# A change to a kernel

A Trainium2 kernel in raw Bass. Each change is traced through the code before it is run; then its result is given, and at the end why.

## The inputs

From the reference program:

~~~python
D_MODEL = 1024
BATCH = 1
SEQ = 256
DEPTH = 4
N_MIXERS = 3
EXPAND = 2
D_INNER = EXPAND * D_MODEL
CONF_KERNEL = 31
SHORT_KERNEL = 3
FOX_HEADS = 16
FOX_HEAD_DIM = D_INNER // FOX_HEADS
Q_BLOCK = 128
NORM_EPS = 1e-6
N_A = (DEPTH + 2) // 3
N_B = (DEPTH + 1) // 3
N_C = DEPTH // 3
DEPTH_2 = 1
HEAD_DIM = 64
REL_BUCKETS = 32
REL_MAX_DIST = 2048
A_HEADS = 8
A_IDX_HEADS = 4
A_IDX_DIM = 64
A_TOPK_MAX = 256
B_HEADS = 8
B_KV_HEADS = 2
B_GROUP = B_HEADS // B_KV_HEADS
B_CMP_LEN = 32
B_CMP_STRIDE = 16
B_SEL_LEN = 64
B_SEL_TOPK_MAX = 16
B_WINDOW = 512
B_Q_BLOCK = 64
C_GROUPS = ((128, 1), (512, 4), (2048, 16))
C_HEADS_PER_GROUP = 4
C_HEADS = C_HEADS_PER_GROUP * len(C_GROUPS)
C_PAD = 2048
REL_HEADS = A_HEADS + B_HEADS + C_HEADS
D_FF = ((8 * D_MODEL + 3 * 256 - 1) // (3 * 256)) * 256
IN_TOTAL = sum(IN_SIZES)
_gather_rows = jax.vmap(lambda a, i: a[i])
_drawn_inputs = setup_inputs
def setup_inputs(seed=0):
    out = dict(first_inputs(seed))
    for name, value in second_inputs(seed + 1).items():
        if name != "x":
            out[name + "_2"] = value
    return out
def setup_inputs(seed=0):
    import zlib
    import numpy as np
    out = dict(_drawn_inputs(seed))
    spreads = {}
    factors = {'a_conv_b': 3.17,
     'a_ln_b': 5.69,
     'b_q_norm': 3.242,
     'b_k_norm': 3.532,
     'qk_norm_g_2': 2.785}
    for name, (base, spread) in spreads.items():
        noise = np.random.default_rng([zlib.crc32(name.encode()), seed]).standard_normal(out[name].shape)
        drawn = base * np.exp(spread * noise) if base else spread * noise
        out[name] = jnp.asarray(drawn.astype(out[name].dtype))
    for name, factor in factors.items():
        out[name] = (out[name] * factor).astype(out[name].dtype)
    return out
~~~

## The kernel

This version passes the check below. Parts that the changes do not touch are left out, as marked.

~~~python
from contextlib import ExitStack
import numpy as np
import concourse.bass as bass
from concourse import mybir
F32 = mybir.dt.float32
F32R = mybir.dt.float32r
ALU = mybir.AluOpType
ACT = mybir.ActivationFunctionType
AX = mybir.AxisListType.X
P = 128
S = 256
TB = S // P
D = 1024
KD = D // P
E = 2048
KE = E // P
# ... lines 17 to 20 left out
TAPS_POOL = TAPS - TAPS_DVE
SHORT = 3
FH = 16
FD = E // FH
# ... lines 25 to 27 left out
NCMP = (S - 32) // 16 + 1
# ... lines 29 to 34 left out
HALVES = 4
HALF = KD * P
UNIT = KD * 2 * P
TABLE = 384
COPIES = 16
ROWS_APART = P // COPIES
HEADS2 = A_H + B_H + C_H
C_ID, C_ONE, C_B64, C_E1, C_E2 = 0, 128, 256, 384, 384 + 31
C_MASK = C_E2 + 62
C_CMP = C_MASK + S
C_END = C_CMP + 2 * NCMP
# ... lines 46 to 51 left out
def constants():
# ... lines 53 to 61 left out
    for tb in range(TB):
        end = 16 * np.arange(NCMP)[None, :] + 31
# ... lines 64 to 78 left out
def program(nc, t, out):
    ctx = ExitStack()
    with ctx:
        place = [(nc.sbuf_base + 31) // 32 * 32]
        def sb(name, cols, rows=P, dt=F32):
# ... lines 84 to 86 left out
        def over(name, at, tiles):
            return nc.alloc_sbuf_tensor_at(name, [P, tiles * S], F32R, offset=at)[:, :].rearrange("p (k t) -> p k t", t=S)
        def sem(name):
            return ctx.enter_context(nc.semaphore(name))
        cst = sb("cst", C_END)
        ident = cst[:, C_ID:C_ID + P]
        ones = cst[:, C_ONE:C_ONE + P]
        blk64 = cst[:, C_B64:C_B64 + P]
        xT = sb("xT", KD * S)[:, :].rearrange("p (k t) -> p k t", t=S)
# ... lines 96 to 101 stand in the diff
        whi = sb("whi", HALVES * HALF, dt=F32R)
        wlo = sb("wlo", HALVES * HALF, dt=F32R)
        at_wide = place[0]
        wide = sb("wide", 38 * S)
        yb = wide[:, 0:KE * S].rearrange("p (k t) -> p k t", t=S)
        zb = wide[:, KE * S:38 * S].rearrange("p (k t) -> p k t", t=S)
        T = wide[:, 0:HEADS2 * S].rearrange("p (h s) -> p h s", s=S)
        oT = wide[:, HEADS2 * S:38 * S].rearrange("p (k t) -> p k t", t=S)
        at_qk = place[0]
        qk = sb("qk", 16 * 2 * S)[:, :].rearrange("p (g a t) -> p g a t", a=2, t=S)
        qk_tiles = qk.rearrange("p g a t -> p (g a) t")
        at_vb = place[0]
        vb_flat = sb("vb", TB * E)
        vb = vb_flat[:, :].rearrange("p (b n) -> p b n", b=TB)
        y_hi = over("y_hi", at_wide, KE)
# ... lines 117 to 122 stand in the diff
            if i < 20:
                return wide[:, (8 + i) * S:(10 + i) * S].rearrange("p (k t) -> p k t", t=S)
            return qk_tiles[:, i - 4:i - 2, :]
        cols = sb("cols", 88 + 96 + 48)
        convw = sb("convw", 2 * TAPS * KE)
        taps = convw[:, :].rearrange("p (j k c) -> p j k c", j=2, k=TAPS)
        small = sb("small", 256)
        s_r = over("s_r", place[0], 18).rearrange("p k t -> p (k t)")
        scratch = sb("scratch", 4608)
# ... lines 132 to 143 left out
        PT = scratch[:, 2304:2304 + 6 * 384].rearrange("p (r w) -> p r w", w=384)
        bank = [ctx.enter_context(nc.psum_tensor(f"bank{i}", [P, 512], F32)) for i in range(8)]
# ... lines 146 to 151 left out
        FQ, FK, QK2, POS, ROWB, ROWC = 48, 49, 50, 56, 88, 88 + 96
        def short_w(k, c):
            return cols[:, ROWC + k * KE + c:ROWC + k * KE + c + 1]
        eps = small[:, 0:1]
        gq = small[:, 1:6]
# ... lines 157 to 166 left out
        half_done = sem("half_done")
# ... lines 168 to 172 left out
        y_split = sem("y_split")
# ... lines 174 to 187 left out
        std_done = sem("std_done")
# ... lines 189 to 193 left out
        def wait(eng, s, value):
            if value > 0:
                eng.wait_ge(s, value)
        def chain(dve, ins):
            steps[0] += 1
            ins.then_inc(step, 1)
            dve.wait_ge(step, steps[0])
        units = []
        def unit_in(w, segments, dve=False, plain=False):
            parts, at = [], 0
            for c0, n in segments:
                parts.append((KD, at, n, w[:, c0:c0 + n].rearrange("(k p) n -> p k n", p=P)))
                at += n
            units.append((at, parts))
            cut(len(units) - 1, True, dve, plain)
            return len(units) - 1
        def unit_out(w, k0, nk, d, dve=True):
            src = w[k0 * P:(k0 + nk) * P, d * P:(d + 1) * P].rearrange("(k p) n -> p k n", p=P)
# ... lines 212 to 217 stand in the diff
            return ring[:, at:at + nk * w].rearrange("p (k n) -> p k n", n=w)
        halves = []
# ... lines 220 to 233 stand in the diff
                if not plain:
                    splits.append(len(halves) - 1)
                n_hi.append(len(splits))
        def hs(u):
            return range(first_half[u], first_half[u + 1] if u + 1 < len(first_half) else len(halves))
        def last(u):
            return hs(u)[-1]
        def is_split(h):
            return n_hi[h] > (n_hi[h - 1] if h else 0)
        def ahead(u):
            q = n_hi[last(u)] - is_split(last(u)) + HALVES - 1
            plain = [v for v in range(u, len(units)) if not is_split(last(v))][:1]
            hs_ = [h for h in splits[:q + 1] if not plain or halves[h][0] < plain[0] + RING]
            return hs_[-1] if hs_ else -1
        def piece(buf, h):
            _, _, k, n, _ = halves[h]
            n = P if n == FH else n
            at = ((n_hi[h] - 1) % HALVES) * HALF
            return buf[:, at:at + k * n].rearrange("p (k n) -> p k n", n=n)
        def landed(eng, u):
            before = sum(len(units[v][1]) for v in range(u % RING, u + 1, RING))
            eng.wait_ge(unit_loaded[u % RING], 16 * before)
        def n_dve(h):
            return sum(halves[i][4] for i in splits[:n_hi[h]])
        def split_ready(pe, h):
            pe.wait_ge(hi_done, n_hi[h])
            if halves[h][4]:
                pe.wait_ge(lo_dve, n_dve(h))
            else:
                pe.wait_ge(lo_pool, n_hi[h] - n_dve(h))
        hi_at, dve_at, pool_at = [0], [0], [0]
        def hi_to(act, h_last):
            while hi_at[0] <= min(h_last, len(halves) - 1):
                h = hi_at[0]
                hi_at[0] += 1
                if not is_split(h):
                    continue
                u, src, k, n, _ = halves[h]
                landed(act, u)
                q = n_hi[h] - 1
                if q >= HALVES:
                    act.wait_ge(half_done, splits[q - HALVES] + 1)
                nc.scalar.copy(piece(whi, h)[:, :, 0:n], src).then_inc(hi_done, 1)
        def lo_to(eng, engine, at, mine, done, h_last):
            while at[0] <= min(h_last, len(halves) - 1):
                h = at[0]
                u, src, k, n, dve = halves[h]
                if is_split(h) and dve == mine:
                    eng.wait_ge(hi_done, n_hi[h])
                    engine.tensor_tensor(piece(wlo, h)[:, :, 0:n], src, piece(whi, h)[:, :, 0:n].bitcast(F32),
                                         ALU.subtract).then_inc(done, 1)
                at[0] += 1
        def lo_dve_to(dve, h_last):
            lo_to(dve, nc.vector, dve_at, True, lo_dve, h_last)
# ... lines 288 to 290 left out
        def group(free):
            groups.append(free)
            return len(groups) - 1
        def take_bank(pe, g):
            if g >= 2:
                wait(pe, *groups[g - 2])
            return bank[g % 2]
        NPH = 6
# ... lines 299 to 316 left out
        def plan_conf(ph, j):
# ... lines 318 to 320 left out
            def z_group(i):
                n["z"].append((group((sz_done, j * 8 + i + 1)), unit_in(w, [(2 * E + i * 2 * P, 2 * P)], True)))
            for c in range(KE):
                n["vg"].append((group((u_done, j * KE + c + 1)), unit_in(w, [(c * P, P), (E + c * P, P)], plain=True)))
                if c % 4 == 3:
                    z_group(c // 4)
            for i in range(4, 8):
                z_group(i)
# ... lines 329 to 355 stand in the diff
        def plan_short(ph):
            w = t["c_w_in"][0]
            n = {"ph": ph, "uc": [], "bz": []}
            for c in range(KE):
                n["uc"].append((group((c_cu, c + 1)), unit_in(w, [(c * P, P), (2 * E + c * P, P)], True)))
                n["bz"].append((group((y_raw, 32 + c + 1)), unit_in(w, [(E + c * P, P), (3 * E + c * P, P)], True)))
            n["out"] = plan_out(t["c_w_out"][0], KE)
# ... lines 363 to 397 left out
        def plan_ffn(ph):
            w = t["w_ffn_in_2"][0]
            n = {"ph": ph}
            n["gu"] = [(group((y_raw, 64 + i + 1)), unit_in(w, [(i * P, P), (FF + i * P, P)], True)) for i in range(KF)]
            n["out"] = plan_out_ffn(ph, t["w_ffn_out_2"][0], KF, KF // 2)
            return n
        conf0 = plan_conf(0, 0)
        fox = plan_fox(1)
        short = plan_short(2)
        conf1 = plan_conf(3, 1)
# ... lines 408 to 414 stand in the diff
        def rms_act(act, ph):
# ... lines 416 to 429 stand in the diff
            for g in range(0 if ph == 0 else 3, 4):
                rms_sum(pe, ph, g)
        def rms_dve(dve, ph):
            dve.wait_ge(std_done, ph + 1)
            nc.vector.reciprocal(rr[:, 0:S], std[:, 0:S]).then_inc(rr_done, 1)
            dve.wait_ge(rr_done, ph + 1)
            def low(g):
                dve.wait_ge(xh_done, 4 * ph + g + 1)
                nc.vector.tensor_tensor(xl[:, 2 * g:2 * g + 2, :], sqb[:, 2 * g:2 * g + 2, :],
                                        xh[:, 2 * g:2 * g + 2, :].bitcast(F32), ALU.subtract).then_inc(xn_done, 1)
            for k in range(KD):
                nc.vector.scalar_tensor_tensor(sqb[:, k, :], xT[:, k, :], norm_g(GAIN[ph], k), rr[:, 0:S],
                                               ALU.mult, ALU.mult).then_inc(xr_done, 1)
# ... lines 443 to 445 left out
        def products(out, pairs):
            n = len(pairs)
            for i, ((lh, ll), (rh, rl)) in enumerate(pairs):
                nc.tensor.matmul(out, lh, rh, start=(i == 0), stop=False)
                nc.tensor.matmul(out, lh, rl, start=False, stop=False)
                mm = nc.tensor.matmul(out, ll, rh, start=False, stop=(i == n - 1))
            return mm
        def proj_T(pe, g, u, first=False, ph=0):
            b = take_bank(pe, g)
            for a, h in enumerate(hs(u)):
                o = b[:, a * S:(a + 1) * S]
                if is_split(h):
                    split_ready(pe, h)
                    wh, wl = piece(whi, h), piece(wlo, h)
                else:
                    landed(pe, u)
                for k in range(KD):
                    if first and a == 0:
                        pe.wait_ge(xn_done, 4 * ph + k // 2 + 1)
                    if not is_split(h):
                        mm = nc.tensor.matmul(o, halves[h][1][:, k, :], sqb[:, k, :], start=(k == 0), stop=(k == KD - 1))
                        continue
                    nc.tensor.matmul(o, wh[:, k, :], xh[:, k, :], start=(k == 0), stop=False)
                    nc.tensor.matmul(o, wh[:, k, :], xl[:, k, :], start=False, stop=False)
                    mm = nc.tensor.matmul(o, wl[:, k, :], xh[:, k, :], start=False, stop=(k == KD - 1))
                mm.then_inc(half_done, 1)
        def proj_N(pe, g, u):
            b = take_bank(pe, g)
            landed(pe, u)
            w = units[u][0]
            for tb in range(TB):
                for k in range(KD):
# ... lines 478 to 501 stand in the diff
                b = take_bank(pe, g)
                hh = [h for u in us for h in hs(u)]
                k0 = 0
                for h in hh:
                    split_ready(pe, h)
                    wh, wl = piece(whi, h), piece(wlo, h)
                    a, kk = divmod(k0, nk)
                    o = b[:, a * S:(a + 1) * S]
                    for k in range(halves[h][2]):
                        if kk + k not in seen:
                            seen.add(kk + k)
                            pe.wait_ge(ready, base + kk + k + 1)
                        nc.tensor.matmul(o, wh[:, k, :], hi[:, kk + k, :], start=(kk + k == 0), stop=False)
                        nc.tensor.matmul(o, wh[:, k, :], lo[:, kk + k, :], start=False, stop=False)
                        mm = nc.tensor.matmul(o, wl[:, k, :], hi[:, kk + k, :], start=False, stop=(kk + k == nk - 1))
                    k0 += halves[h][2]
                    mm.then_inc(half_done, 1)
        def group_done(eng, u):
            eng.wait_ge(half_done, last(u) + 1)
        def act_ahead(act, u):
            hi_to(act, ahead(u))
        def dve_ahead(dve, u):
            lo_dve_to(dve, ahead(u))
        def out_act(act, n):
            end = n["out"][-1][0]
            for kb, g, u in n["out"]:
                if kb == end and g >= 1:
                    rms_square(act, n["ph"] + 1, g - 1)
                act_ahead(act, u)
        def out_dve(dve, n):
            end = n["out"][-1][0]
            for kb, g, u in n["out"]:
# ... lines 534 to 540 stand in the diff
                act_ahead(act, us[-1])
        def out_dve_ffn(dve, n):
            for i, (g, us) in enumerate(n["out"]):
                dve_ahead(dve, us[-1])
                group_done(dve, us[-1])
                nc.vector.tensor_tensor(xT[:, 2 * i:2 * i + 2, :], bank[g % 2][:, :].rearrange("p (a t) -> p a t", t=S),
                                        xT[:, 2 * i:2 * i + 2, :], ALU.add).then_inc(x_done, 1)
        yr = sb("yr", 3 * S)[:, :].rearrange("p (r t) -> p r t", t=S)
        def y_slot(eng, m):
            wait(eng, y_split, m - 2)
            return yr[:, m % 3, :]
        def y_high(act, m, dst):
            act.wait_ge(y_raw, m + 1)
            nc.scalar.copy(dst, yr[:, m % 3, :]).then_inc(y_hid, 1)
        def y_low(dve, m, hi, dst):
            dve.wait_ge(y_hid, m + 1)
            nc.vector.tensor_tensor(dst, yr[:, m % 3, :], hi.bitcast(F32), ALU.subtract).then_inc(y_split, 1)
        for n_, y0 in ((conf0, 0), (fox, 16), (short, 32), (conf1, 48), (ffn, 64)):
# ... lines 559 to 561 left out
        def conf_z(act, n, i):
# ... lines 563 to 565 left out
            nc.scalar.activation(zb[:, 2 * i:2 * i + 2, :], bank[g % 2][:, :].rearrange("p (a t) -> p a t", t=S),
                                 ACT.Silu).then_inc(sz_done, 1)
        def conf_act(act, n):
# ... lines 569 to 579 left out
            def square(c):
                act.wait_ge(conv_done, j * KE + c + 1)
                wait(act, sqm_done, j * KE + c - 3)
                nc.scalar.activation(sq4[:, c % 4, :], yb[:, c, :], ACT.Square).then_inc(sqd_done, 1)
            sigmoid(0)
            for c in range(KE):
                act.wait_ge(u_done, j * KE + c + 1)
                for i in range(TAPS_POOL):
# ... lines 588 to 594 left out
                    src = up[:, c % 3, k:k + S]
# ... lines 596 to 659 left out
                nc.gpsimd.tensor_tensor(y_slot(pool, n["y0"] + c), yb[:, c, :], zb[:, c, :], ALU.mult).then_inc(y_raw, 1)
            lo_pool_to(pool, last(n["out"][-1][2]))
        def conf_dve(dve, n):
# ... lines 663 to 681 left out
            for c in range(KE + 1):
                if c < KE:
# ... lines 684 to 686 left out
                    for k in range(TAPS_DVE):
# ... lines 688 to 693 left out
                        if prev[a] is None and a == 1 and c >= 3:
                            ins = nc.vector.scalar_tensor_tensor(to[:, a, :], src, w, shift, ALU.mult, ALU.add)
                        elif prev[a] is None:
                            ins = nc.vector.tensor_scalar(to[:, a, :], src, w, None, ALU.mult)
                        else:
                            dve.wait_ge(step, prev[a])
                            ins = nc.vector.scalar_tensor_tensor(to[:, a, :], src, w, to[:, a, :], ALU.mult, ALU.add)
# ... lines 701 to 790 left out
        def qk_pe(pe, A, j, ready=None):
# ... lines 792 to 812 left out
                    nc.vector.tensor_tensor_reduce(Lb[:, p % 6, c0:c1], bank[2 + p % 2][:, c0:c1], part["bias"](tb), 1.0,
                                                   -3.0e38, ALU.add, ALU.max, mstat[:, r, 3 * tb + i:3 * tb + i + 1])\
# ... lines 815 to 853 left out
        def tr_pe(pe, A, j):
            for i, part in enumerate(A.jobs[j]["parts"]):
                p = A.first[j] + i
                pe.wait_ge(A.norm_done, 2 * p + 2)
                wait(pe, A.pt_copied, p - 1)
                b = bank[4 + p % 2]
                if part.get("cmp"):
                    for tb in range(TB):
                        mm = nc.tensor.transpose(b[0:NCMP, tb * P:(tb + 1) * P], Lb[:, p % 6, tb * P:tb * P + NCMP], ident)
                else:
                    for m in range(3):
                        mm = nc.tensor.transpose(b[:, m * P:(m + 1) * P], Lb[:, p % 6, m * P:(m + 1) * P], ident)
                mm.then_inc(A.tr_done, 1)
        def pt_act(act, A, j):
            for i, part in enumerate(A.jobs[j]["parts"]):
                p = A.first[j] + i
                act.wait_ge(A.tr_done, p + 1)
                wait(act, A.pv_done, p - 5)
                rows_, w = (NCMP, S) if part.get("cmp") else (P, 3 * P)
                nc.scalar.copy(PT[0:rows_, p % 6, 0:w], bank[4 + p % 2][0:rows_, 0:w]).then_inc(A.pt_copied, 1)
        def pv_pe(pe, A, j):
            job = A.jobs[j]
            tile, half, mw = job["tile"], job["half"], job["width"]
            for s, v in job.get("v_waits", []):
                pe.wait_ge(s, v)
            if half == 0:
                wait(pe, A.o_done, A.o_base + tile - 1 if tile >= 2 else 0)
            o = bank[6 + tile % 2][64 * half:64 * half + mw, :]
            n = len(job["parts"])
            for i, part in enumerate(job["parts"]):
                p = A.first[j] + i
                pe.wait_ge(A.pt_copied, p + 1)
                if part.get("cmp"):
                    mm = nc.tensor.matmul(o[:, 0:S], part["v"](0), PT[0:NCMP, p % 6, 0:S], start=(i == 0), stop=(i == n - 1))
                else:
                    nc.tensor.matmul(o[:, 0:S], part["v"](0), PT[:, p % 6, 0:S], start=(i == 0), stop=False)
                    mm = nc.tensor.matmul(o[:, P:S], part["v"](1), PT[:, p % 6, S:S + P], start=False, stop=(i == n - 1))
                mm.then_inc(A.pv_done, 1)
        fw = sg[0:FH, :, :]
        ssr = std[0:FH, :]
# ... lines 894 to 900 stand in the diff
        def sel_h(h, n):
            return c_sel[:, h:h + 1].to_broadcast((c_rows, n))
        fox_jobs = []
        for h in range(FH):
            part = {"q": qk[:, h, 0, :], "k": qk[:, h, 1, :],
                    "more": [(lambda tb, h=h: sel_h(h, P), lambda tb: c_neg[:, 0:(tb + 1) * P]),
                             (lambda tb: c_hl[:, tb * P:(tb + 1) * P], lambda tb, h=h: sel_h(h, (tb + 1) * P))],
# ... lines 908 to 917 stand in the diff
            g, u = n["f"]
            act_ahead(act, u)
            group_done(act, u)
            nc.scalar.activation(fw[:, 0, :], bank[g % 2][0:FH, 0:S], ACT.Identity, bias=fb).then_inc(f_e, 1)
            act.wait_ge(f_e, 1)
            nc.scalar.activation(fw[:, 1, :], fw[:, 0, :], ACT.Abs).then_inc(f_e, 1)
            act.wait_ge(f_e, 2)
# ... lines 925 to 956 stand in the diff
                    y_high(act, n["y0"] + j - 3, y_hi[:, j - 3, :])
            for h in (FH - 2, FH - 1):
                y_high(act, n["y0"] + h, y_hi[:, h, :])
            out_act(act, n)
# ... lines 961 to 1006 stand in the diff
        def fox_pe(pe, n):
# ... lines 1008 to 1044 stand in the diff
        cac = scratch[:, 1800:1800 + 2 * S].rearrange("p (r w) -> p r w", w=S)
        def short_act(act, n):
            rms_act(act, n["ph"])
            for c in range(KE):
                g, u = n["uc"][c]
                act_ahead(act, u)
                group_done(act, u)
                wait(act, c_cu, c - 1)
                nc.scalar.copy(ccg[:, c % 2, :], bank[g % 2][:, S:2 * S]).then_inc(c_cg, 1)
# ... lines 1054 to 1056 left out
                wait(act, y_raw, n["y0"] + c - 1 if c >= 2 else 0)
                nc.scalar.activation(csz[:, c % 2, :], bank[g % 2][:, S:2 * S], ACT.Silu).then_inc(c_sz, 1)
# ... lines 1059 to 1062 left out
        def short_dve(dve, n):
# ... lines 1064 to 1066 left out
            for c in range(KE):
# ... lines 1068 to 1070 left out
                nc.vector.tensor_tensor(cup[:, c % 2, 2:S + 2], bank[g % 2][:, 0:S], ccg[:, c % 2, :], ALU.mult).then_inc(c_cu, 1)
# ... lines 1072 to 1080 left out
                nc.vector.tensor_tensor(y_slot(dve, n["y0"] + c), bank[g % 2][:, 0:S], cac[:, c % 2, :], ALU.mult).then_inc(y_raw, 1)
# ... lines 1082 to 1093 left out
        for i, (kind, g, u) in enumerate(mixers["in"]):
# ... lines 1095 to 1101 left out
        IK, IQ = qk[:, 0, 1, :], qk[:, 1, :, :]
        AQ, BQ, KS, KW, CQ, CK = 2, 4, 6, 7, 8, 11
# ... lines 1104 to 1133 left out
        for hh in range(C_SLOTS):
# ... lines 1135 to 1335 left out
            def scale(m, q, b):
                dve.wait_ge(m_rb, m + 1)
                s0 = RAW_OF[normed[q]]
                gcol = gain[0 if s0 == 0 else AQ if s0 < BQ else BQ if s0 < KS else KS if s0 < CQ else CQ if s0 < CK else CK]
                wd = S if s0 == 0 else 2 * S
                flat = qk[:, s0, :, :].rearrange("p a t -> p (a t)")[:, 0:wd]
                nc.vector.scalar_tensor_tensor(flat, flat, gcol, b[:, 0:wd], ALU.mult, ALU.mult).then_inc(m_n, 1)
# ... lines 1343 to 1390 left out
            def sums(q):
                pe.wait_ge(m_sq, q + 1)
                nc.tensor.matmul(bank[7][0:32, :], cst[:, C_E2 + 30 - 2 * q:C_E2 + 62 - 2 * q], msq[q % 2],
                                 start=(q == 0), stop=(q == NORMED - 1)).then_inc(m_ss, 1)
# ... lines 1395 to 1436 left out
            def spread(m, b):
                wait(pe, m_n, m - 1)
                rows_q = sel_early[:, m * P:(m + 1) * P] if m < len(EARLY) else sel_late[:, (m - len(EARLY)) * P:(m - len(EARLY) + 1) * P]
                nc.tensor.matmul(b[:, :], rows_q, mrr_hi, start=True, stop=False)
                nc.tensor.matmul(b[:, :], rows_q, mrr_lo, start=False, stop=True).then_inc(m_rb, 1)
# ... lines 1442 to 1491 left out
                nc.vector.tensor_tensor(y_slot(dve, n["y0"] + i), bank[g % 2][:, S:2 * S], sg[:, i % 2, :], ALU.mult).then_inc(y_raw, 1)
# ... lines 1493 to 1643 left out
    cst, hot, sel = constants()
# ... lines 1645 to 1652 left out
~~~

## The check

Each version is built for the chip and then run in the instruction-level simulator with its race detector on. The run must end, and the outputs must be finite and agree with the reference within bounds. A version can fail by a data race, a semaphore race, a deadlock, NaN or inf, wrong values, a read of memory that it has not written, or a refusal by the build. The simulator fills memory that was never written with NaN and refuses most reads of bytes that still belong to an earlier tile.

## Change 1, to the kernel above

~~~diff
--- before.py
+++ after.py
@@ -96,6 +96,7 @@
         sqb = sb("sqb", KD * S)[:, :].rearrange("p (k t) -> p k t", t=S)
         xh = sb("xh", KD * S, dt=F32R)[:, :].rearrange("p (k t) -> p k t", t=S)
         xl = sb("xl", KD * S, dt=F32R)[:, :].rearrange("p (k t) -> p k t", t=S)
+        at_std = place[0]
         std = sb("std", 2 * S)
         rr = sb("rr", 2 * S)
         ring = sb("ring", RING * UNIT)
@@ -117,6 +118,7 @@
         y_lo = over("y_lo", at_wide + 4 * KE * S, KF)
         h_lo = over("h_lo", at_qk, KF)
         m_hl = over("m_hl", at_vb, 2 * KD)
+        std_r = over("std_r", at_std, 2).rearrange("p k t -> p (k t)")
         def mixt(i):
             if i < 8:
                 return sqb[:, i:i + 2, :]
@@ -212,6 +214,11 @@
             units.append((P, [(nk, 0, P, src)]))
             cut(len(units) - 1, False, dve)
             return len(units) - 1
+        def unit_rows(w, k0, nk, c0, width, per):
+            src = w[k0 * P:(k0 + nk) * P, c0:c0 + width].rearrange("(k p) n -> p k n", p=P)
+            units.append((width, [(nk, 0, width, src)]))
+            cut(len(units) - 1, False, True, rows_of=per)
+            return len(units) - 1
         def raw(u, nk):
             w = units[u][0]
             at = (u % RING) * UNIT
@@ -220,14 +227,14 @@
         splits = []
         n_hi = []
         first_half = []
-        def cut(u, by_columns, dve, plain=False):
+        def cut(u, by_columns, dve, plain=False, rows_of=None):
             first_half.append(len(halves))
             w, nk = units[u][0], units[u][1][0][0]
             src = raw(u, nk)
             if by_columns:
                 pieces = [(src[:, :, c:min(c + P, w)], nk, min(P, w - c)) for c in range(0, w, P)]
             else:
-                per = -(-nk // -(-nk // KD))
+                per = rows_of or -(-nk // -(-nk // KD))
                 pieces = [(src[:, k:min(k + per, nk), :], min(per, nk - k), w) for k in range(0, nk, per)]
             for i, (ap, k, n) in enumerate(pieces):
                 halves.append((u, ap, k, n, dve and len(halves) % 2 == 0))
@@ -329,27 +336,21 @@
             n["out"] = plan_out(t["a_w_out"][j], KE)
             return n
         f_raw, f_sq, f_ss, f_std, f_rr = sem("f_raw"), sem("f_sq"), sem("f_ss"), sem("f_std"), sem("f_rr")
-        f_rb, f_n, f_c, f_v, f_z, f_e = sem("f_rb"), sem("f_n"), sem("f_c"), sem("f_v"), sem("f_z"), sem("f_e")
+        f_rb, f_n, f_c, f_e = sem("f_rb"), sem("f_n"), sem("f_c"), sem("f_e")
+        f_bk, f_ev = sem("f_bk"), sem("f_ev")
+        FOX_PAIRS = [("z", 0), ("v", 0), ("v", 1), ("z", 1), ("v", 2), ("z", 2), ("v", 3), ("z", 3)]
+        def evicted(kind, h):
+            return (f_ev, 2 * FOX_PAIRS.index((kind, h // 4)) + 2)
         def plan_fox(ph):
             w = t["b_w_in"][0]
             n = {"ph": ph}
             n["f"] = (group((f_e, 1)), unit_in(w, [(4 * E, FH)], True))
-            n["qk"] = [(group((f_raw, i + 1)), unit_in(w, [(i % 2 * E + i // 2 * 2 * P, 2 * P)], True)) for i in range(FH)]
-            n["z"], n["v"], n["rb"], n["at"] = [], [], [], {}
-            for j in range(-2, FH):
-                if j == 0:
-                    n["rb"] += [group((f_n, 2 * i + 2)) for i in range(2)]
-                if 0 <= j < FH - 2:
-                    n["rb"].append(group((f_n, 2 * j + 6)))
-                if j < 0 or (j >= 3 and j % 2 == 1 and len(n["z"]) < 8):
-                    i = len(n["z"])
-                    n["z"].append((group((f_z, i + 1)), unit_in(w, [(3 * E + i * 2 * P, 2 * P)], True)))
-                    n["at"][j] = ("z", i)
-                elif j % 2 == 0:
-                    i = len(n["v"])
-                    n["v"].append((group((f_v, i + 1)), unit_in(w, [(2 * E + i * 2 * P, 2 * P)], plain=True)))
-                    n["at"][j] = ("v", i)
-            assert len(n["z"]) == len(n["v"]) == 8 and len(n["rb"]) == FH
+            n["qk"] = [[unit_rows(w, 2 * i, 2, (G % 2) * E + G // 2 * 8 * P, 8 * P, 1) for i in range(4)] for G in range(4)]
+            n["slots"] = []
+            for s, (kind, i) in enumerate(FOX_PAIRS):
+                c0 = (3 if kind == "z" else 2) * E + i * 4 * P
+                n["slots"] += [(kind, i, s, a, unit_rows(w, 4 * a, 4, c0, 4 * P, 2)) for a in range(2)]
+            n["obank"] = (0, 1, 2, 3)
             n["out"] = plan_out(t["b_w_out"][0], KE)
             return n
         c_cg, c_cu, c_sz = sem("c_cg"), sem("c_cu"), sem("c_sz")
@@ -408,7 +409,7 @@
         mixers = plan_mixers(4)
         ffn = plan_ffn(5)
         GAIN = [0, 2, 3, 1, 4, 5]
-        rms_bank = bank[2]
+        rms_bank = [bank[7 if ph == 2 else 2] for ph in range(NPH)]
         def rms_square(act, ph, g):
             act.wait_ge(x_done, 4 * ph + g + 1)
             nc.scalar.activation(sqb[:, 2 * g:2 * g + 2, :], xT[:, 2 * g:2 * g + 2, :], ACT.Square).then_inc(sq_done, 1)
@@ -416,14 +417,14 @@
             for g in range(0 if ph == 0 else 3, 4):
                 rms_square(act, ph, g)
             act.wait_ge(ss_done, ph + 1)
-            nc.scalar.activation(std[:, 0:S], rms_bank[:, 0:S], ACT.Sqrt, scale=1.0 / D, bias=eps).then_inc(std_done, 1)
+            nc.scalar.activation(std[:, 0:S], rms_bank[ph][:, 0:S], ACT.Sqrt, scale=1.0 / D, bias=eps).then_inc(std_done, 1)
             for g in range(4):
                 act.wait_ge(xr_done, KD * ph + 2 * g + 2)
                 nc.scalar.copy(xh[:, 2 * g:2 * g + 2, :], sqb[:, 2 * g:2 * g + 2, :]).then_inc(xh_done, 1)
         def rms_sum(pe, ph, g):
             pe.wait_ge(sq_done, 4 * ph + g + 1)
             for k in (2 * g, 2 * g + 1):
-                mm = nc.tensor.matmul(rms_bank[:, 0:S], ones, sqb[:, k, :], start=(k == 0), stop=(k == KD - 1))
+                mm = nc.tensor.matmul(rms_bank[ph][:, 0:S], ones, sqb[:, k, :], start=(k == 0), stop=(k == KD - 1))
             if g == 3:
                 mm.then_inc(ss_done, 1)
         def rms_pe(pe, ph):
@@ -478,24 +479,29 @@
                     mm = nc.tensor.matmul(b[:, tb * S:tb * S + w], sqb[:, k, tb * P:(tb + 1) * P], raw(u, KD)[:, k, :],
                                           start=(k == 0), stop=(k == KD - 1))
             mm.then_inc(half_done, len(hs(u)))
-        def out_pe(pe, n, hi, lo, nk, ready, base=0):
-            for kb, g, u in n["out"]:
-                b = bank[4 + g]
-                for a, h in enumerate(hs(u)):
-                    o = b[:, a * S:(a + 1) * S]
-                    split_ready(pe, h)
-                    wh, wl = piece(whi, h), piece(wlo, h)
-                    for k in range(KD):
-                        kk = kb * KD + k
-                        if g == 0 and a == 0:
-                            pe.wait_ge(ready, base + kk + 1)
-                        first, end = kk == 0 and a == 0, kk == nk - 1
-                        nc.tensor.matmul(o, wh[:, k, :], hi[:, kk, :], start=first, stop=False, skip_group_check=True)
-                        nc.tensor.matmul(o, wh[:, k, :], lo[:, kk, :], start=False, stop=False, skip_group_check=True)
-                        mm = nc.tensor.matmul(o, wl[:, k, :], hi[:, kk, :], start=False, stop=end, skip_group_check=True)
-                    mm.then_inc(half_done, 1)
-                if kb == nk // KD - 1 and g >= 1:
-                    rms_sum(pe, n["ph"] + 1, g - 1)
+        def out_pe(pe, n, hi, lo, nk, ready, base=0, at=0):
+            for i in range(at, len(n["out"])):
+                out_unit(pe, n, i, hi, lo, nk, ready, base)
+        def out_bank(n, g):
+            return bank[n.get("obank", (4, 5, 6, 7))[g]]
+        def out_unit(pe, n, i, hi, lo, nk, ready, base):
+            kb, g, u = n["out"][i]
+            b = out_bank(n, g)
+            for a, h in enumerate(hs(u)):
+                o = b[:, a * S:(a + 1) * S]
+                split_ready(pe, h)
+                wh, wl = piece(whi, h), piece(wlo, h)
+                for k in range(KD):
+                    kk = kb * KD + k
+                    if g == 0 and a == 0:
+                        pe.wait_ge(ready, base + kk + 1)
+                    first, end = kk == 0 and a == 0, kk == nk - 1
+                    nc.tensor.matmul(o, wh[:, k, :], hi[:, kk, :], start=first, stop=False, skip_group_check=True)
+                    nc.tensor.matmul(o, wh[:, k, :], lo[:, kk, :], start=False, stop=False, skip_group_check=True)
+                    mm = nc.tensor.matmul(o, wl[:, k, :], hi[:, kk, :], start=False, stop=end, skip_group_check=True)
+                mm.then_inc(half_done, 1)
+            if kb == nk // KD - 1 and g >= 1:
+                rms_sum(pe, n["ph"] + 1, g - 1)
         def out_pe_ffn(pe, n, hi, lo, nk, ready, base):
             seen = set()
             for g, us in n["out"]:
@@ -534,7 +540,7 @@
                 dve_ahead(dve, u)
                 if kb == end:
                     group_done(dve, u)
-                    nc.vector.tensor_tensor(xT[:, 2 * g:2 * g + 2, :], bank[4 + g][:, :].rearrange("p (a t) -> p a t", t=S),
+                    nc.vector.tensor_tensor(xT[:, 2 * g:2 * g + 2, :], out_bank(n, g)[:, :].rearrange("p (a t) -> p a t", t=S),
                                             xT[:, 2 * g:2 * g + 2, :], ALU.add).then_inc(x_done, 1)
         def out_act_ffn(act, n):
             for g, us in n["out"]:
@@ -894,7 +900,7 @@
         c_rows = 32 + FH
         c_sel = y_lo[0:c_rows, 16, 0:FH]
         c_hl, c_neg = y_lo[0:c_rows, 17, :], y_lo[0:c_rows, 18, :]
-        rr_hl = y_lo[0:c_rows, 19:21, :].rearrange("p a t -> p (a t)")
+        rr_hl = [y_lo[0:c_rows, 19:21, :].rearrange("p a t -> p (a t)"), std_r[0:c_rows, :]]
         f_hi, f_lo = sem("f_hi"), sem("f_lo")
         f_ch = sem("f_ch")
         cpos, csum = sq4[0:FH, 0, :], sq4[0:FH, 1, :]
@@ -908,10 +914,23 @@
                     "bias": lambda tb: cst[:, C_MASK + P:C_MASK + S] if tb == 0 else cst[:, C_MASK:C_MASK + S],
                     "v": lambda sblk, h=h: vb[:, sblk, h * P:(h + 1) * P]}
             fox_jobs.append({"parts": [part], "tile": h, "half": 0, "width": P, "waits": [(f_n, 4 * (h // 2) + 4)],
-                             "v_waits": [(f_v, h // 2 + 1)]})
+                             "v_waits": [evicted("v", h)]})
         fox_jobs[0]["waits"].append((f_c, 7))
         AF = Jobs("fox", fox_jobs, y_raw, fox["y0"])
-        fsq = [scratch[:, 900 + 512 * i:900 + 512 * i + 512] for i in range(2)]
+        fsq = [scratch[:, 900 + 512 * i:900 + 512 * i + 512] for i in range(4)]
+        def tile_ready(eng, n, G, b):
+            if b < 3:
+                eng.wait_ge(f_bk, 3 * G + b + 1)
+            else:
+                group_done(eng, n["qk"][G][3])
+        def slot_unit(n, j):
+            return n["slots"][2 + j][4] if 2 + j < len(n["slots"]) else n["out"][2 + j - len(n["slots"])][2]
+        LOOP_SLOTS = 2 * len(FOX_PAIRS) - 2
+        def rb_row(s):
+            m, a = divmod(s, 2)
+            return 4 * (2 * (m // 4) + a) + m % 4
+        def rb_bank(s):
+            return bank[4 + s % 2]
         def fox_act(act, n):
             act.wait_ge(skew_written, 64)
             rms_act(act, n["ph"])
@@ -925,32 +944,49 @@
             nc.scalar.activation(fw[:, 1, :], fw[:, 1, :], ACT.Exp, scale=-1.0).then_inc(f_e, 1)
             act.wait_ge(f_e, 3)
             nc.scalar.activation(fw[:, 1, :], fw[:, 1, :], ACT.Ln, bias=1.0).then_inc(f_e, 1)
-            for h, (g, u) in enumerate(n["qk"]):
-                act_ahead(act, u)
+            def root(stage):
+                act.wait_ge(f_ss, 8 * stage + 8)
+                nc.scalar.activation(ssr, bank[7][0:FH, :], ACT.Sqrt, scale=1.0 / FD, bias=eps[0:FH, :]).then_inc(f_std, 1)
+            def high(stage):
+                act.wait_ge(f_rr, stage + 1)
+                nc.scalar.copy(rr_hl[stage][0:FH, :], rr[0:FH, :]).then_inc(f_hi, 1)
+            for G in range(4):
+                for i, u in enumerate(n["qk"][G]):
+                    act_ahead(act, u)
+                    if (G, i) == (0, 2):
+                        act.wait_ge(f_c, 5)
+                        nc.scalar.copy(c_hl[0:FH, :], csum).then_inc(f_ch, 1)
+                    if (G, i) == (2, 1):
+                        root(0)
+                    if (G, i) == (2, 2):
+                        high(0)
+                for b in range(4):
+                    act.wait_ge(f_raw, 4 * G + b + 1)
+                    wait(act, f_ss, 4 * G - 3 + b)
+                    h = G // 2 * 8 + 2 * b
+                    nc.scalar.activation(fsq[b].rearrange("p (r t) -> p r t", t=S), qk[:, h:h + 2, G % 2, :], ACT.Square).then_inc(f_sq, 1)
+            def evict(j):
+                kind, i, s, a, u = n["slots"][2 + j]
+                if a == 0:
+                    return
                 group_done(act, u)
-                wait(act, f_ss, h - 1)
-                nc.scalar.activation(fsq[h % 2], bank[g % 2][:, :], ACT.Square).then_inc(f_sq, 1)
-                nc.scalar.copy(qk[:, h // 2 * 2:h // 2 * 2 + 2, h % 2, :], bank[g % 2][:, :].rearrange("p (r t) -> p r t", t=S)).then_inc(f_raw, 1)
-            act.wait_ge(f_c, 5)
-            nc.scalar.copy(c_hl[0:FH, :], csum).then_inc(f_ch, 1)
-            act.wait_ge(f_ss, FH)
-            nc.scalar.activation(ssr, bank[7][0:FH, :], ACT.Sqrt, scale=1.0 / FD, bias=eps[0:FH, :]).then_inc(f_std, 1)
-            act.wait_ge(f_rr, 1)
-            nc.scalar.copy(rr_hl[0:FH, :], rr[0:FH, :]).then_inc(f_hi, 1)
-            for j in range(-2, FH + 1):
-                if 0 <= j < FH:
+                for b in range(2):
+                    if kind == "z":
+                        nc.scalar.activation(zb[:, 4 * i + 2 * b:4 * i + 2 * b + 2, :], bank[b][:, :].rearrange("p (a t) -> p a t", t=S),
+                                             ACT.Silu).then_inc(f_ev, 1)
+                    else:
+                        nc.scalar.copy(vb[:, b, i * 4 * P:(i + 1) * 4 * P], bank[b][:, :]).then_inc(f_ev, 1)
+            act_ahead(act, n["slots"][0][4])
+            root(1)
+            high(1)
+            hi_to(act, last(slot_unit(n, 0)))
+            evict(-1)
+            for j in range(FH + 1):
+                if j < FH:
                     exps_act(act, AF, j)
-                if j in n["at"]:
-                    kind, i = n["at"][j]
-                    g, u = n[kind][i]
-                    act_ahead(act, u)
-                    group_done(act, u)
-                    if kind == "z":
-                        nc.scalar.activation(zb[:, 2 * i:2 * i + 2, :], bank[g % 2][:, :].rearrange("p (a t) -> p a t", t=S),
-                                             ACT.Silu).then_inc(f_z, 1)
-                    else:
-                        nc.scalar.copy(vb[:, :, i * S:(i + 1) * S], bank[g % 2][:, :].rearrange("p (b n) -> p b n", b=TB))\
-                            .then_inc(f_v, 1)
+                hi_to(act, last(slot_unit(n, j + 1)))
+                if j < LOOP_SLOTS:
+                    evict(j)
                 if j >= 1:
                     pt_act(act, AF, j - 1)
                 if j >= 3:
@@ -961,46 +997,63 @@
         def fox_dve(dve, n):
             rms_dve(dve, n["ph"])
             dve_ahead(dve, n["f"][1])
+            nc.vector.tensor_scalar(rr_hl[0], cst[0:c_rows, 0:2 * S], 0.0, None, ALU.mult).then_inc(f_c, 1)
+            nc.vector.tensor_scalar(rr_hl[1], cst[0:c_rows, 0:2 * S], 0.0, None, ALU.mult).then_inc(f_c, 1)
+            nc.vector.tensor_tensor(c_sel, ident[0:c_rows, 0:FH], ident[0:c_rows, 32:32 + FH], ALU.add).then_inc(f_c, 1)
+            nc.vector.tensor_scalar(c_hl, cst[0:c_rows, C_MASK:C_MASK + S], 0.0, None, ALU.mult).then_inc(f_c, 1)
             dve.wait_ge(f_e, 4)
-            nc.vector.scalar_tensor_tensor(cpos, fw[:, 0, :], 0.0, fw[:, 1, :], ALU.min, ALU.subtract).then_inc(f_c, 1)
-            dve.wait_ge(f_c, 1)
+            chain(dve, nc.vector.scalar_tensor_tensor(cpos, fw[:, 0, :], 0.0, fw[:, 1, :], ALU.min, ALU.subtract))
             nc.vector.tensor_tensor_scan(csum, ones[0:FH, 0:1].to_broadcast((FH, S)), cpos, 0.0, ALU.mult, ALU.add).then_inc(f_c, 1)
-            nc.vector.tensor_scalar(c_hl, cst[0:c_rows, C_MASK:C_MASK + S], 0.0, None, ALU.mult).then_inc(f_c, 1)
-            nc.vector.tensor_scalar(rr_hl, cst[0:c_rows, 0:2 * S], 0.0, None, ALU.mult).then_inc(f_c, 1)
-            nc.vector.tensor_tensor(c_sel, ident[0:c_rows, 0:FH], ident[0:c_rows, 32:32 + FH], ALU.add).then_inc(f_c, 1)
-            for g, u in n["qk"]:
-                dve_ahead(dve, u)
-            dve.wait_ge(f_ch, 1)
-            nc.vector.tensor_tensor(c_hl[32:c_rows, :], csum, c_hl[0:FH, :].bitcast(F32), ALU.subtract).then_inc(f_c, 1)
-            dve.wait_ge(f_c, 6)
-            nc.vector.tensor_scalar(c_neg, c_hl.bitcast(F32), -1.0, None, ALU.mult).then_inc(f_c, 1)
-            dve.wait_ge(f_std, 1)
-            nc.vector.reciprocal(rr[0:FH, :], ssr).then_inc(f_rr, 1)
-            dve.wait_ge(f_hi, 1)
-            nc.vector.tensor_tensor(rr_hl[32:c_rows, :], rr[0:FH, :], rr_hl[0:FH, :].bitcast(F32), ALU.subtract).then_inc(f_lo, 1)
-            def scale(i):
-                dve.wait_ge(f_rb, i + 1)
-                gain = gq[:, 0:1] if i % 2 == 0 else cols[:, FK:FK + 1]
+            def scale(s):
+                dve.wait_ge(f_rb, s + 1)
+                m, a = divmod(s, 2)
+                gain = gq[:, 0:1] if a == 0 else cols[:, FK:FK + 1]
                 for r in range(2):
-                    at = qk[:, i // 2 * 2 + r, i % 2, :]
-                    nc.vector.scalar_tensor_tensor(at, at, gain, bank[n["rb"][i] % 2][:, r * S:(r + 1) * S], ALU.mult, ALU.mult).then_inc(f_n, 1)
-            dve_ahead(dve, n["z"][1][1])
-            for i in range(2):
-                scale(i)
+                    at = qk[:, 2 * m + r, a, :]
+                    nc.vector.scalar_tensor_tensor(at, at, gain, rb_bank(s)[:, r * S:(r + 1) * S], ALU.mult, ALU.mult).then_inc(f_n, 1)
+            def inverse(stage):
+                dve.wait_ge(f_std, stage + 1)
+                nc.vector.reciprocal(rr[0:FH, :], ssr).then_inc(f_rr, 1)
+            def low(stage):
+                dve.wait_ge(f_hi, stage + 1)
+                nc.vector.tensor_tensor(rr_hl[stage][32:c_rows, :], rr[0:FH, :], rr_hl[stage][0:FH, :].bitcast(F32), ALU.subtract)\
+                    .then_inc(f_lo, 1)
+            for G in range(4):
+                for i, u in enumerate(n["qk"][G]):
+                    dve_ahead(dve, u)
+                    if (G, i) == (0, 2):
+                        dve.wait_ge(f_ch, 1)
+                        nc.vector.tensor_tensor(c_hl[32:c_rows, :], csum, c_hl[0:FH, :].bitcast(F32), ALU.subtract).then_inc(f_c, 1)
+                        dve.wait_ge(f_c, 6)
+                        nc.vector.tensor_scalar(c_neg, c_hl.bitcast(F32), -1.0, None, ALU.mult).then_inc(f_c, 1)
+                    if (G, i) == (2, 1):
+                        inverse(0)
+                    if (G, i) == (2, 2):
+                        low(0)
+                    if G == 3:
+                        scale(2 * i)
+                        scale(2 * i + 1)
+                for b in range(4):
+                    tile_ready(dve, n, G, b)
+                    h = G // 2 * 8 + 2 * b
+                    nc.vector.tensor_copy(qk[:, h:h + 2, G % 2, :], bank[b][:, :].rearrange("p (r t) -> p r t", t=S)).then_inc(f_raw, 1)
+            dve_ahead(dve, n["slots"][0][4])
+            inverse(1)
+            low(1)
+            lo_dve_to(dve, last(slot_unit(n, 0)))
             for j in range(FH + 3):
                 if j < FH:
-                    if j in n["at"]:
-                        kind, i = n["at"][j]
-                        lo_dve_to(dve, last(n[kind][i][1]))
                     scores_dve(dve, AF, j)
-                    if j + 2 < FH:
-                        scale(j + 2)
+                lo_dve_to(dve, last(slot_unit(n, j + 1)))
+                if 2 <= j < 10:
+                    scale(j + 6)
                 if 1 <= j <= FH:
                     norm_dve(dve, AF, j - 1)
                 if j >= 3:
                     y_low(dve, n["y0"] + j - 3, y_hi[:, j - 3, :], y_lo[:, j - 3, :])
                 if 2 <= j < FH + 2:
                     h = j - 2
+                    dve.wait_ge(*evicted("z", h))
                     dve.wait_ge(AF.pv_done, h + 1)
                     nc.vector.tensor_tensor(y_slot(dve, n["y0"] + h), bank[6 + h % 2][:, 0:S], zb[:, h, :], ALU.mult).then_inc(y_raw, 1)
             out_dve(dve, n)
@@ -1008,37 +1061,102 @@
             rms_pe(pe, n["ph"])
             g, u = n["f"]
             proj_T(pe, g, u, True, n["ph"])
-            def sums(h):
-                pe.wait_ge(f_sq, h + 1)
-                nc.tensor.matmul(bank[7][0:FH, :], cst[:, C_E1 + 15 - h:C_E1 + 15 - h + FH], fsq[h % 2],
-                                 start=(h == 0), stop=(h == FH - 1)).then_inc(f_ss, 1)
-            for h, (g, u) in enumerate(n["qk"]):
-                proj_T(pe, g, u)
-                if h >= 1:
-                    sums(h - 1)
-            proj_T(pe, *n["z"][0])
-            sums(FH - 1)
-            proj_T(pe, *n["z"][1])
-            for i in range(2):
-                fox_rb(pe, n, i)
+            def sums(i):
+                pe.wait_ge(f_sq, i + 1)
+                if i == 8:
+                    pe.wait_ge(f_std, 1)
+                nc.tensor.matmul(bank[7][0:FH, :], cst[:, C_E1 + 15 - i:C_E1 + 15 - i + FH], fsq[i % 4],
+                                 start=(i % 8 == 0), stop=(i % 8 == 7)).then_inc(f_ss, 1)
+            def triple(o, k, wh, wl, first):
+                nc.tensor.matmul(o, wh, xh[:, k, :], start=first, stop=False, skip_group_check=True)
+                nc.tensor.matmul(o, wh, xl[:, k, :], start=False, stop=False, skip_group_check=True)
+                return nc.tensor.matmul(o, wl, xh[:, k, :], start=False, stop=(k == KD - 1), skip_group_check=True)
+            def qk_half(G, k, h):
+                split_ready(pe, h)
+                wh, wl = piece(whi, h), piece(wlo, h)
+                for b in range(4):
+                    if k == 0 and G == 0 and b == 0:
+                        pe.wait_ge(f_e, 1)
+                    if k == 0 and G >= 1:
+                        pe.wait_ge(f_raw, 4 * G - 3 + b)
+                    for r in range(2):
+                        c = (2 * b + r) * P
+                        mm = triple(bank[b][:, r * S:(r + 1) * S], k, wh[:, 0, c:c + P], wl[:, 0, c:c + P], k == 0 and r == 0)
+                    if k == KD - 1 and b < 3:
+                        mm.then_inc(f_bk, 1)
+                mm.then_inc(half_done, 1)
+            def z_half(k0, h):
+                split_ready(pe, h)
+                wh, wl = piece(whi, h), piece(wlo, h)
+                for kk in range(2):
+                    for c in range(4):
+                        mm = triple(bank[c // 2][:, c % 2 * S:(c % 2 + 1) * S], k0 + kk, wh[:, kk, c * P:(c + 1) * P],
+                                    wl[:, kk, c * P:(c + 1) * P], k0 + kk == 0 and c % 2 == 0)
+                mm.then_inc(half_done, 1)
+            def v_half(k0, h):
+                split_ready(pe, h)
+                wh, wl = piece(whi, h), piece(wlo, h)
+                for kk in range(2):
+                    k = k0 + kk
+                    for tb in range(TB):
+                        o, ts = bank[tb][:, :], slice(tb * P, (tb + 1) * P)
+                        nc.tensor.matmul(o, xh[:, k, ts], wh[:, kk, :], start=(k == 0), stop=False)
+                        nc.tensor.matmul(o, xh[:, k, ts], wl[:, kk, :], start=False, stop=False)
+                        mm = nc.tensor.matmul(o, xl[:, k, ts], wh[:, kk, :], start=False, stop=(k == KD - 1))
+                mm.then_inc(half_done, 1)
+            def slot_half(j, hh):
+                kind, i, s, a, u = n["slots"][2 + j]
+                if a == 0 and hh == 0:
+                    if s == 0:
+                        pe.wait_ge(f_raw, 16)
+                    else:
+                        pe.wait_ge(f_ev, 2 * s)
+                (z_half if kind == "z" else v_half)(4 * a + 2 * hh, hs(u)[hh])
+            def spread(s):
+                if s in (0, 8):
+                    pe.wait_ge(f_lo, s // 8 + 1)
+                if s < 8:
+                    wait(pe, f_n, 2 * s - 2)
+                else:
+                    pe.wait_ge(AF.pt_copied, s - 7)
+                nc.tensor.matmul(rb_bank(s)[:, :], sel_h(rb_row(s), P), rr_hl[s // 8], start=True, stop=True).then_inc(f_rb, 1)
+            for G in range(4):
+                for k in range(KD):
+                    qk_half(G, k, hs(n["qk"][G][k // 2])[k % 2])
+                    if G and k == 0:
+                        for b in range(4):
+                            sums(4 * G - 4 + b)
+                    if G == 3 and 1 <= k < 5:
+                        spread(2 * k - 2)
+                        spread(2 * k - 1)
+            slot_half(-2, 0)
+            for b in range(4):
+                sums(12 + b)
+            slot_half(-2, 1)
+            for hh in range(2):
+                slot_half(-1, hh)
             for j in range(FH + 2):
                 if j < FH:
                     qk_pe(pe, AF, j)
-                    if j + 2 < FH:
-                        fox_rb(pe, n, j + 2)
-                    if j in n["at"]:
-                        kind, i = n["at"][j]
-                        (proj_N if kind == "v" else proj_T)(pe, *n[kind][i])
+                if j < LOOP_SLOTS:
+                    slot_half(j, 0)
+                    if 2 <= j < 10:
+                        spread(j + 6)
+                    slot_half(j, 1)
+                else:
+                    i = j - LOOP_SLOTS
+                    if i < 2:
+                        pe.wait_ge(f_ev, 2 * len(FOX_PAIRS))
+                    else:
+                        pe.wait_ge(AF.ttr_done, 2 * (FH - 3 + i))
+                    out_unit(pe, n, i, y_hi, y_lo, KE, y_split, n["y0"])
                 if 1 <= j <= FH:
+                    if 2 <= j - 1 < 10:
+                        pe.wait_ge(f_n, 2 * (j + 6))
                     tr_pe(pe, AF, j - 1)
                 if j >= 2:
                     pv_pe(pe, AF, j - 2)
-            out_pe(pe, n, y_hi, y_lo, KE, y_split, n["y0"])
-        def fox_rb(pe, n, i):
-            if i == 0:
-                pe.wait_ge(f_lo, 1)
-            b = take_bank(pe, n["rb"][i])
-            nc.tensor.matmul(b[:, :], sel_h(i, P), rr_hl, start=True, stop=True).then_inc(f_rb, 1)
+            out_pe(pe, n, y_hi, y_lo, KE, y_split, n["y0"], 4)
         cup = scratch[:, 0:2 * (S + 2)].rearrange("p (r w) -> p r w", w=S + 2)
         ccg = scratch[:, 600:600 + 2 * S].rearrange("p (r w) -> p r w", w=S)
         csz = scratch[:, 1200:1200 + 2 * S].rearrange("p (r w) -> p r w", w=S)
~~~

### Trace

1. Hunks in order.
- `at_std`, `std_r`: F32R view over the 2*S columns of `std`.
- `unit_rows`, `cut(rows_of=)`: row-blocked weight units in `ring`, `whi`, `wlo`.
- `plan_fox`: 16 qk units, 16 slot units, `obank` 0..3; semaphores `f_bk`, `f_ev` replace `f_v`, `f_z`.
- `rms_bank` becomes a list, bank 7 for phase 2.
- `out_pe` is divided into `out_unit`/`out_bank`; `out_dve` reads `out_bank`.
- `rr_hl` becomes two buffers, `fsq` four.
- `fox_act`, `fox_dve`, `fox_pe`: new loops over G, slots, spreads and early out units.

2. Sizes. A qk unit is 2 row tiles of 1024 columns, 2048 = `UNIT`; its half is 1x1024 = `HALF`. A slot unit is 4x512 with halves 2x512 = 1024. Both fit. `fsq[3]` ends at column 900+2048 = 2948 of 4608. It overlaps `PT` (from 2304), but its last reader is `sums(15)`, which precedes `qk_pe(0)` on the PE, and matmuls complete in order. Closed.

3. Are the bytes shared by `std`, `ssr` and `rr_hl[1]` ordered? DVE zeroes rows 0:48 after its own reciprocal, as one of the `f_c` increments. Five come before ACT's wait at (0,2): `rr_hl[0]`, `rr_hl[1]`, `c_sel`, `c_hl`, `csum`. ACT waits `f_c, 5` at (0,2) before `root(0)`. `high(0)` waits `f_rr` 1 before `root(1)` rewrites `ssr`. `high(1)` waits `f_rr` 2 before it overwrites those bytes. Rows 16:32 remain zero. Closed.

4. Sums. `sums(i)` puts tile i = 4G+b in row i; i=8 restarts bank 7 behind `f_std` 1. `rb_row(9)`: m=4, a=1 gives 4*(2+1)+0 = 12, which is G=3, b=0, heads 8 and 9, side k. `scale(9)` touches `qk[:, 8+r, 1]`. Correct. The reuse of `fsq[b]` waits `f_ss` 4G-3+b, which is `sums(4G-4+b)`. Closed.

5. PSUM start flags. `triple` starts only at k=0, r=0 (or c%2==0). The PSUM page of the Trainium skill says a start clears the bits of the whole bank, and a later non-start write overwrites where the bit is clear. The second half column range is written after the first's triple, so it overwrites and then accumulates. Closed.

6. Banks 4 and 5. Spread s<8 waits `f_n` 2s-2, the scale of s-2. At j=2, `spread(8)` uses bank 4 and waits `pt_copied` 1, head 0. At j=3, `tr_pe(2)` on bank 4 waits `f_n` 18, `scale(8)`. At j=10, `tr_pe(9)` waits `f_n` 32, `scale(15)` on bank 5. Closed.

7. Banks 0 to 3. G>=1 waits `f_raw` 4G-3+b; the first slot waits `f_raw` 16; slot s waits `f_ev` 2s; out unit 0 waits `f_ev` 16. Out units 2 and 3 wait `ttr_done` 30 and 32. The increment line of `ttr_done` is left out; two per head fits `norm_done` 2p+2. The phase 2 sum in bank 7 follows the `y_split` of head 15. Closed as far as printed.

8. Evictions. v1 is slots 4 and 5, evicted at j=3, `f_ev` 6; `pv_pe(4)` runs at j=6. z3 is slots 14 and 15, evicted at j=13; DVE reads `zb` 12 at j=14. Closed.

9. Progress in G=3. At k=4 the PE waits `f_n` 10 for `spread(6)`, so `scale(4)` is needed. DVE first runs `dve_ahead` for unit 2, up to half k=8, which reuses the slot of k=4. PE has issued `qk_half(3, 4)` before that spread, so ACT can split, DVE can subtract, and the scale follows. Closed.

10. Progress in the head loop, j=2. PE `spread(8)` needs `pt_act(0)`, at ACT j=1, after `hi_to(slot_unit(2))` (reusing slots of unit 0, done at PE j=0) and `evict(1)` (PE j=1). DVE `lo_dve_to` of slot unit 3 needs ACT j=2 after `exps_act(2)`, which follows `scores_dve(2)`. No cycle.

11. Progress at the tail. The loops differ in length: ACT has `for j in range(FH + 1)`, last j=16; DVE has `for j in range(FH + 3)`, last j=18. Both call `slot_unit(n, j + 1)`, and the DVE call stands outside `if j < FH`.
- ACT j=16: `slot_unit(17)`, index 19, is out[3]. This is the furthest unit ACT splits inside the loop.
- DVE j=16: also out[3]; satisfied by ACT j=16, whose slot reuse needs out[1], done by the PE at j=15. DVE then makes the product of head 14.
- DVE j=17: `slot_unit(18)`, index 20, is out[4]. `lo_to` does `eng.wait_ge(hi_done, n_hi[h])` for each DVE half of out[4], before the product of head 15 (h = j-2).
- ACT after its loop: `for h in (FH - 2, FH - 1): y_high(...)`, before `out_act`. `y_high` for head 15 waits `y_raw` 16+15+1 = 32, which only the DVE product at j=17 supplies.

12. Does the cycle close? ACT waits for `y_raw` 32; DVE waits for the `hi_done` of out[4] before producing it; the copies for out[4] stand behind ACT's wait. ACT's queue is strict FIFO, so nothing passes it. The PE cannot supply either count. The one condition is that out[4] has a half assigned to DVE. `cut` assigns `dve and len(halves) % 2 == 0`; out units have two consecutive halves (a=0,1), so one index is even. The `dve` flag is passed in `plan_out`, which is left out. Every printed split `unit_in` call passes `True`, `unit_out` defaults to `True`, and `out_dve` calls `dve_ahead` per out unit. The flag is therefore very probably set, though not shown. With the flag off, `lo_to` skips the halves and there is no wait.

13. Other tail places. `fox` keeps one group where the old plan had 1+16+8+8+16 = 49, so bank parity for `short` is unchanged; its first projection waits `xn_done`, after all reads of the out banks. The pool's fox loop is left out; nothing printed depends on removed names there.

14. Forecast. Data, banks and values close in the printed lines. The ranked fault is the ACT/DVE cycle at DVE j=17, met on every schedule if out[4] has its DVE half. The remaining doubt is the hidden `plan_out` flag. The run should hang near the end of the fox head loop.

Verdict before the run: it deadlocks (chance of passing: 27 in 100).

### Result

The version deadlocked.

~~~text
DeadlockException: Deadlock detected!
simulate(): machine quiescent with 20 timeline(s) still parked — deadlock:
  core 0 I-15563: parked on SemWait { wait: SyncWait { sync_type: semaphore, id: 105, ant_name: Some("hi_done"), wait_mode: sem_ge_imm, wait_value: Some(107), wait_reg: None }, receive_overhead_ns: 7 }
  core 0 I-1722: parked on SemWait { wait: SyncWait { sync_type: semaphore, id: 105, ant_name: Some("hi_done"), wait_mode: sem_ge_imm, wait_value: Some(106), wait_reg: None }, receive_overhead_ns: 35 }
[cut]
~~~

## Trying a fix

Steps 11 and 12 found this fault. Counting splits (32 through `conf0`, then 1, 32, 32) puts out[4] at `hi_done` 106 and 107. The waiters are likely DVE and pool; the message is cut. DVE's loop look-ahead must stop at out[3], where ACT's stops.

~~~diff
--- before.py
+++ after.py
@@ -1045,5 +1045,6 @@
                 if j < FH:
                     scores_dve(dve, AF, j)
-                lo_dve_to(dve, last(slot_unit(n, j + 1)))
+                if j <= FH:
+                    lo_dve_to(dve, last(slot_unit(n, j + 1)))
                 if 2 <= j < 10:
                     scale(j + 6)
~~~

At j=17 DVE now makes the product of head 15 without out[4], so `y_raw` reaches 32 and ACT reaches `out_act`. At j=18 `y_low` follows, and `out_dve` takes up the skipped halves through `dve_ahead`. No count, semaphore or address changes. The risk is in what the hang hid: the final out units on banks 0 to 3, the phase 2 sum in bank 7, and the values. The printed waits appear to order them. Chance of passing: 85 in 100.

The patched version passed the check.

The run confirms that keeping DVE's look-ahead at out[3] through j=16 ends the deadlock, and that the tail behind it agrees with the reference. The patched version was not run on a chip. The patch cures the fault. It gives up DVE's early work on out[4] and out[5], which `out_dve` does later. Naming the pool as a waiter was a guess, since the pool's fox loop is left out; the PE's `split_ready` for the first half of out[4] waits for the same 106. No other printed place needs the edit.

## Why change 1 failed

An in-order engine must not wait for work that its partner issues only after a result which that engine issues behind the wait. Before the change, DVE's look-ahead in this loop stood inside `if j < FH:` and `if j in n["at"]:`. It reached no further than the unit of trip j, which ACT had split by the end of its own trip j, and no out unit before `out_dve`. A chip would hang too: the wait cycle is in the code, and the PSUM page of the Trainium skill calls the ScalarE and VectorE queues strict FIFO.

The trace in hindsight. The verdict was right: the version deadlocked. Steps 11 and 12 decided it, and both hold. Step 12 rested on the left-out `plan_out` flag. If out units have the two halves that `out_unit` indexes, the halves of out[4] are 137 and 138 in `halves`, so the even one is the second, whose count is 107. The patched version, which edits only DVE's look-ahead and passes, bears out that the flag is set. Steps 7 and 13 rested on the left-out `ttr_done` increment and pool loop; the patched version keeps both and passes. The stated 27 left more doubt than that one flag deserved.

To carry over. When look-ahead work on two in-order engines is driven by loops of different length, compare the furthest unit each reaches at every tail trip. Check that the consumer does not wait for a unit whose producer first waits, directly or through another engine, for a result that the consumer issues behind that wait.
